# A change to a kernel

A Trainium2 kernel in raw Bass. Each change is traced through the code before it is run; then its result is given, and at the end why.

## The inputs

From the reference program:

~~~python
D_MODEL = 1024
BATCH = 1
SEQ = 512
DEPTH = 1
HEAD_DIM = 64
RWKV_HEADS = 4
RWKV_N = 64
RWKV_W = RWKV_HEADS * RWKV_N
RWKV_DECAY_RANK = 64
RWKV_AAA_RANK = 64
RWKV_GATE_RANK = 128
RWKV_LN_EPS = 64e-5
MLSTM_HEADS = 4
MLSTM_DV = 64
MLSTM_DK = 32
MLSTM_W = MLSTM_HEADS * MLSTM_DV
MLSTM_CONV = 4
MLSTM_CHUNK = 64
GATE_SOFTCAP = 15.0
SWA_Q_HEADS = 4
SWA_KV_HEADS = 2
SWA_WINDOW = 128
SWA_W = SWA_Q_HEADS * HEAD_DIM
SWA_KV_W = SWA_KV_HEADS * HEAD_DIM
FOX_HEADS = 4
FOX_W = FOX_HEADS * HEAD_DIM
ATTN_BLOCK = 128
REL_BUCKETS = 32
REL_MAX_DIST = 128
D_FF = 2816
FFN_CONV = 3
NORM_EPS = 1e-6
RWKV_SPLITS = (RWKV_W, RWKV_W, RWKV_W, RWKV_DECAY_RANK, RWKV_AAA_RANK, RWKV_GATE_RANK)
MLSTM_SPLITS = (2 * MLSTM_HEADS * MLSTM_DK, MLSTM_W, MLSTM_W, MLSTM_HEADS, MLSTM_HEADS)
SWA_SPLITS = (SWA_W, SWA_KV_W, SWA_KV_W)
FOX_SPLITS = (FOX_W, FOX_W, FOX_W, FOX_HEADS)
GROUP_SPLITS = (sum(RWKV_SPLITS), sum(MLSTM_SPLITS), sum(SWA_SPLITS), sum(FOX_SPLITS))
CHUNK = 64
def setup_inputs(seed=0):
    out = dict(first_inputs(seed))
    for name, value in second_inputs(seed + 1).items():
        if name != "x":
            out[name + "_2"] = value
    return out
def setup_inputs(seed=0):
    import zlib
    import numpy as np
    out = dict(_drawn_inputs(seed))
    spreads = {}
    factors = {'rwkv_w_up': 3.314,
     'rwkv_ln_b': 5.078,
     'mlstm_conv_b': 2.866,
     'mlstm_b_i': 8.0,
     'swa_sinks': 8.0,
     'ffn_conv_b': 4.006,
     'ffn1_norm_2': 8.0,
     'mix_norm_2': 3.45,
     'b_a_2': 61.751,
     'gla_out_norm_2': 64.0,
     'ffn2_norm_2': 31.92,
     'final_norm_2': 7.455}
    for name, (base, spread) in spreads.items():
        noise = np.random.default_rng([zlib.crc32(name.encode()), seed]).standard_normal(out[name].shape)
        drawn = base * np.exp(spread * noise) if base else spread * noise
        out[name] = jnp.asarray(drawn.astype(out[name].dtype))
    for name, factor in factors.items():
        out[name] = (out[name] * factor).astype(out[name].dtype)
    return out
~~~

## The kernel

This version passes the check below. Parts that the changes do not touch are left out, as marked.

~~~python
import math
from contextlib import ExitStack
import numpy as np
import concourse.bass as bass
from concourse import mybir
F = mybir.dt.float32
R = mybir.dt.float32r
ALU = mybir.AluOpType
ACT = mybir.ActivationFunctionType
AX = mybir.AxisListType
MUL, ADD, SUB, MAX, MIN = ALU.mult, ALU.add, ALU.subtract, ALU.max, ALU.min
T = 512
NEG = -1.0e30
class Queue:
    def __init__(self, nc, ctx, name):
        self.name = name
        self.sem = ctx.enter_context(nc.semaphore("s_" + name))
        self.items, self.n, self.passed = [], 0, {}
    def wait(self, *points):
        for d in points:
            if isinstance(d, list):
                self.wait(*d)
            elif d is not None and self.passed.get(id(d[0]), 0) < d[1]:
                self.passed[id(d[0])] = d[1]
                self.items.append((None, d[0], d[1]))
    def do(self, fn, *points):
        self.n += 1
        self.put(fn, self.sem, 1, *points)
        return (self.sem, self.n)
    def put(self, fn, sem, by, *points):
        self.wait(*points)
        self.items.append((fn, sem, by))
    def quiet(self, fn, *points):
        self.put(fn, None, 0, *points)
    def dma(self, fn, counter, *points):
        counter.n += 16
        self.put(fn, counter.sem, 16, *points)
        return (counter.sem, counter.n)
    def run(self, eng):
        for fn, sem, by in self.items:
            if fn is None:
                eng.wait_ge(sem, by)
            elif sem is None:
                fn(eng)
            else:
                fn(eng).then_inc(sem, by)
class Counter:
    def __init__(self, nc, ctx, name):
        self.sem, self.n = ctx.enter_context(nc.semaphore("d_" + name)), 0
class Bank:
    def __init__(self, nc, ctx, name):
        self.t = ctx.enter_context(nc.psum_tensor(name, [128, 512], F))
        self.free = None
class Banks:
    def __init__(self, banks):
        self.banks, self.i = banks, 0
    def next(self):
        b = self.banks[self.i % len(self.banks)]
        self.i += 1
        return b
class Prog:
    def __init__(self, nc, ctx):
        self.nc, self.ctx = nc, ctx
        self.pe = Queue(nc, ctx, "pe")
        self.av = Queue(nc, ctx, "act")
        self.dv = Queue(nc, ctx, "dve")
        self.po = Queue(nc, ctx, "pool")
        self.count = 0
    def sb(self, ctx, shape, dt=F):
        self.count += 1
        return ctx.enter_context(self.nc.sbuf_tensor(f"t{self.count}", list(shape), dt))
    def counter(self):
        self.count += 1
        return Counter(self.nc, self.ctx, f"c{self.count}")
    def act(self, out, in_, func, *deps, bias=0.0, scale=1.0, accum=None):
        return self.av.do(lambda e: e.activation(out, in_, func, bias=bias, scale=scale,
                                                 **({} if accum is None else {"accum_out": accum})), *deps)
    def copy(self, out, in_, *deps, q=None):
        if q is None or q is self.av:
            return self.av.do(lambda e: e.activation(out, in_, ACT.Copy), *deps)
        return q.do(lambda e: e.tensor_copy(out, in_), *deps)
    def tt(self, out, a, b, op, *deps, q=None):
        return (q or self.dv).do(lambda e: e.tensor_tensor(out, a, b, op), *deps)
    def ts(self, out, a, s1, s2, op0, op1, *deps, q=None):
        if s2 is None:
            return (q or self.dv).do(lambda e: e.tensor_scalar(out, a, s1, None, op0), *deps)
        return (q or self.dv).do(lambda e: e.tensor_scalar(out, a, s1, s2, op0, op1), *deps)
    def stt(self, out, a, s, b, op0, op1, *deps):
        return self.dv.do(lambda e: e.scalar_tensor_tensor(out=out, in0=a, scalar=s, in1=b, op0=op0, op1=op1), *deps)
    def reduce(self, out, in_, op, *deps):
        return self.dv.do(lambda e: e.tensor_reduce(out, in_, AX.X, op), *deps)
    def recip(self, out, in_, *deps):
        return self.dv.do(lambda e: e.reciprocal(out, in_), *deps)
    def scan(self, out, d0, d1, init, op0, op1, *deps):
        return self.dv.do(lambda e: e.tensor_tensor_scan(out, d0, d1, init, op0, op1), *deps)
    def mset(self, out, v, *deps, q=None):
        return (q or self.po).do(lambda e: e.memset(out, v), *deps)
    def mm(self, out, w, x, start, stop, *deps, last=False):
        fn = lambda e: e.matmul(out, w, x, start=start, stop=stop, skip_group_check=True)
        return self.pe.do(fn, *deps) if last else self.pe.quiet(fn, *deps)
    def tr(self, out, in_, ident, *deps, last=False):
        fn = lambda e: e.transpose(out, in_, ident)
        return self.pe.do(fn, *deps) if last else self.pe.quiet(fn, *deps)
RAW, CUT = 3, 5
class Stream:
    def __init__(self, p, ctx, units):
        sem = lambda n: ctx.enter_context(p.nc.semaphore(n))
        self.p, self.units = p, units
        self.raw = [p.sb(ctx, [128, 1024]) for _ in range(RAW)]
        self.hi = [p.sb(ctx, [128, 512], R) for _ in range(CUT)]
        self.lo = [p.sb(ctx, [128, 512], R) for _ in range(CUT)]
        self.s_load = [sem(f"s_load{n}") for n in range(RAW)]
        self.s_head, self.s_tail, self.s_used = sem("s_head"), sem("s_tail"), sem("s_used")
        self.pieces = [(u, h, min(h + 4, nk) - h) for u, (_, nk) in enumerate(units) for h in range(0, nk, 4)]
        self.cut = self.at = 0
    def loads(self, sp, others):
        cut = np.cumsum([(nk + 3) // 4 for _, nk in self.units])
        for u, (src, nk) in enumerate(self.units):
            if u == 1:
                others(sp)
            if u >= RAW:
                sp.wait_ge(self.s_tail, int(cut[u - RAW]))
            sp.dma_start(self.raw[u % RAW][:, 0:nk * 128], src).then_inc(self.s_load[u % RAW], 16)
        for n in range(min(RAW, len(self.units))):
            sp.wait_ge(self.s_load[n], 16 * len(range(n, len(self.units), RAW)))
    def ahead(self, n):
        for i in range(self.cut, min(self.at + n, len(self.pieces))):
            self.split(i)
            self.cut = i + 1
    def split(self, i):
        u, h, nk = self.pieces[i]
        raw = self.raw[u % RAW][:, h * 128:(h + nk) * 128]
        hi, lo = self.hi[i % CUT][:, 0:nk * 128], self.lo[i % CUT][:, 0:nk * 128]
        self.p.av.put(lambda e: e.activation(hi, raw, ACT.Copy), self.s_head, 1,
                         (self.s_load[u % RAW], 16 * (u // RAW + 1)), (self.s_used, i - CUT + 1))
        self.p.dv.put(lambda e: e.tensor_tensor(lo, raw, hi.bitcast(F), SUB), self.s_tail, 1,
                         (self.s_head, i + 1))
    def product(self, *args):
        g = self.parts(*args)
        while True:
            try:
                next(g)
            except StopIteration as end:
                return end.value
# ... lines 145 to 169 left out
def pipeline(groups):
    groups, live = list(groups), []
    while groups or live:
        if groups:
            live += groups.pop(0)
        for g in list(live):
            try:
                next(g)
            except StopIteration:
                live.remove(g)
        yield
def drive(gens, turns=()):
    live = [[g, n] for g, n in zip(gens, list(turns) + [1] * (len(gens) - len(turns)))]
    while live:
        for item in list(live):
            for _ in range(item[1]):
                try:
                    next(item[0])
                except StopIteration:
                    live.remove(item)
                    break
VEC = ["norm_mix_pre", "norm_mix_post", "norm_ffn_pre", "norm_ffn_post", "rwkv_mu", "rwkv_w0", "rwkv_a0",
# ... lines 192 to 194 left out
WID = {"norm_mix_pre": 8, "norm_mix_post": 8, "norm_ffn_pre": 8, "norm_ffn_post": 8, "rwkv_mu": 8,
# ... lines 196 to 203 left out
NVEC = _at
CST = {"ident": 128, "ones": 128, "bones": 128,
# ... lines 206 to 212 left out
NCST = _at
CA = CPOS["m64"]
CB = CPOS["flip"]
# ... lines 216 to 219 left out
    def put(name, a, off=0):
        c[0:a.shape[0], CPOS[name] + off:CPOS[name] + off + a.shape[1]] = a
# ... lines 222 to 246 left out
def mixer1(p, A, bank, W, pk, cA, col, hH, hL, rB, state, rstd_of, tap):
    ident, ones, bones = (cA[:, CPOS[n]:CPOS[n] + 128] for n in ("ident", "ones", "bones"))
    HALF = [slice(0, 64), slice(64, 128)]
    def four(ap, w=128):
        return ap.rearrange("p (q t) -> p q t", q=4)
    def over(mask, n=4):
        return mask.unsqueeze(1).broadcast_to([128, n, 128])
    def run(xh, xl, fence, scratch, sq, acc):
# ... lines 255 to 265 left out
        C = {n: cb[:, CPOS[n] - CB:CPOS[n] - CB + CST[n]] for n in ("flip", "upS", "upI", "loM", "upM0", "neg",
                                                                      "reset128")}
        zp = [tile(T + 3) for _ in range(2)]
        zpf = [p.mset(t[:, 0:3], 0.0) for t in zp]
        par = tile(16)
        mu = pk[:, POS["rwkv_mu"]:POS["rwkv_mu"] + 8]
# ... lines 272 to 287 left out
        VX = tile(1024)
        PP = tile(1280)
        O = [tile(256) for _ in range(2)]
        TR, UT, hb = tile(), tile(144), tile(1024)
        sm = tile(72)
        Y = {}
# ... lines 294 to 296 left out
        def proj():
            def product():
                b = pb.next()
                m = yield from W.parts(b.t[:, :], 1, xh, xl, b.free)
                if not end:
                    p.rms()
                end["pe"] = m
                return b, m
            def plain(dst, *deps):
                b, m = yield from product()
                b.free = end["rB"] = t = p.tt(dst, b.t[:, :], rB[:, :], MUL, m, state["rB"], *deps)
                return t
            def halves(tiles, *deps):
                b, m = yield from product()
                for a in range(2):
                    t = p.stt(tiles[a][HALF[a], :], b.t[HALF[a], :], 0.125, rB[HALF[a], :], MUL, MUL, m,
                              state["rB"], *deps)
                b.free = end["rB"] = t
                return t
            def padded():
                b, m = yield from product()
                s = slot[0] = 1 - slot[0]
                b.free = end["rB"] = t = p.tt(zp[s][:, 3:], b.t[:, :], rB[:, :], MUL, m, state["rB"], zpf[s])
                return s, t
            def shifted(dst, i):
                s, t = yield from padded()
                a = p.act(dst[:, :], zp[s][:, 3:], ACT.Copy, t, scale=par[:, i:i + 1])
                zpf[s] = t = p.stt(dst[:, :], zp[s][:, 2:T + 2], col("rwkv_mu", i), dst[:, :], MUL, ADD, a)
                return t
# ... lines 326 to 333 left out
            yield
            z0 = [p.mset(sqz[j][a][HALF[1 - a], :], 0.0, q=p.dv) for j in range(2) for a in range(2)][-1]
            for j in range(2):
                tok["sq", j] = [(yield from halves(sqz[j])), z0]
# ... lines 338 to 342 left out
            for n in range(3):
                tok["rkv", 1, n] = yield from shifted(rkv[1][n], 2 * n + 1)
                yield
            z0 = [p.mset(fqz[j][a][HALF[1 - a], :], 0.0, q=p.dv) for j in range(2) for a in range(2)][-1]
            for j in range(2):
                tok["fq", j] = [(yield from halves(fqz[j])), z0]
# ... lines 349 to 376 left out
        P, PT = [sq[0], sq[1]], [acc, PP]
        pfree, tfree = [None, None], [None, None]
        ofree, oset, count = [None, None], [None, None], [0]
        def block(i, h, terms, width, vs, vt, v, dst, sink, *deps):
# ... lines 381 to 401 left out
            pfree[n] = m
            b.free = c = p.copy(PT[n][:, 0:width], b.t[:, 0:width], m, tfree[n], q=p.av if n else p.dv)
            a = e if sink is None else p.tt(s2, s2, s3, ADD, e, e2)
            r = p.recip(s2, s2, a)
# ... lines 406 to 413 left out
        def turn(i, Yp, ys):
            yield
            b = ab.next()
            for c in range(2):
                m = p.tr(b.t[:, 128 * c:128 * c + 128], O[i % 2][:, 128 * c:128 * c + 128], ident, b.free,
                         oset[i % 2], last=c == 1)
            ofree[i % 2] = m
            for c in range(2):
                t = p.copy(Yp[c][:, 128 * i:128 * i + 128], b.t[:, 128 * c:128 * c + 128], m)
            b.free = Y[ys] = Y[ys + 1] = t
        def tokens(src, dst, ready, *deps):
            b = ab.next()
            for n in range(4):
                m = p.tr(b.t[:, 128 * n:128 * n + 128], src[:, 128 * n:128 * n + 128], ident, ready, b.free,
                         last=n == 3)
            b.free = t = dst(m, b)
            return t
        def blocks_of(block_of, Yp, ys):
            groups = []
            for i in range(4):
                for h in (0, 2):
                    groups.append([block_of(i, h), block_of(i, h + 1)])
                    if h == 0 and i:
                        groups[-1].insert(0, turn(i - 1, Yp, ys))
            return pipeline(groups + [[turn(3, Yp, ys)]])
        def attention():
# ... lines 440 to 451 left out
            b.free = t = p.tt(oh[0:4, 384:768], oh[0:4, 384:768], b.t[0:4, 0:384], ADD, m)
            t = p.av.dma(lambda e: e.dma_start(scratch.ap(), oh[0:4, 384:768]), l2, t)
            tfree[1] = t
            while "gates" not in tok:
# ... lines 456 to 470 left out
            yield
            z = p.mset(TR[:, :], 0.0, a, q=p.dv)
            c = p.ts(TR[64:68, :], G2[64:68, :], -1.0, None, MUL, None, z)
            f = p.copy(G2[0:4, :], G2[32:36, :], c, q=p.dv)
            u = p.tt(TR[0:4, :], X[0:4, :], G2[0:4, :], SUB, f)
            g = p.scan(X[0:4, :], TR[0:4, :], TR[0:4, :], 0.0, MAX, MAX, u)
# ... lines 477 to 481 left out
            yield
            tok["UT"] = tokens(TR, lambda m, b: p.copy(UT[:, :].rearrange("p (n c) -> p n c", n=4),
                                                       four(b.t[:, :])[:, :, 0:36], m), tok["TR"])
            H = hb
# ... lines 486 to 491 left out
            SV = VX[:, 0:T]
            vt = tokens(sv, lambda m, b: p.copy(SV, b.t[:, :], m), tok["sv"])
            def swa_block(i, h):
                s0, width = (0, 128) if i == 0 else (128 * (i - 1), 256)
                kv = h // 2
                q = sqz[h % 2][kv][:, 128 * i:128 * i + 128]
                terms = [(q, sk[:, s0:s0 + width], 0, width),
                         (C["flip"], H[:, 256 * h + 256 - width:256 * h + 256], 0, width)]
                return block(i, h, terms, width, range(s0 // 128, i + 1), vt,
                             lambda n: SV[:, 128 * n + 64 * kv:128 * n + 64 * kv + 64],
                             O[i % 2], col("sinks", h), tok["sq", h % 2], tok["sk"], tH)
# ... lines 503 to 507 left out
            FV = VX[:, 0:1024].rearrange("p (n c) -> p n c", n=4)
            for j in range(2):
                vt = tokens(fv[j], lambda m, b, j=j: p.copy(FV[:, :, 128 * j:128 * j + 128], four(b.t[:, :]), m,
                                                         used["swa"]), tok["fv", j])
            def fox_block(i, h):
                j, a = h // 2, h % 2
                width = 128 * (i + 1)
                terms = [(fqz[j][a][:, 128 * i:128 * i + 128], fk[j][:, 0:width], 0, width),
                         (ident[:, 64 + h:65 + h].broadcast_to([128, 128]), TR[:, 0:width], 0, width),
                         (ident, C["neg"], width - 128, width)]
                return block(i, h, terms, width, range(i + 1), vt, lambda n: FV[:, n, 64 * h:64 * h + 64],
                             O[i % 2], None, tok["fq", j], tok["fk", j], tok["TR"])
            yield from blocks_of(fox_block, ysf[2:4], 6)
            used["fox"] = [(q.sem, q.n) for q in (p.pe, p.dv, p.av)]
        def mlstm():
# ... lines 523 to 529 left out
            for h in range(4):
                z = p.mset(mqz[h][:, :], 0.0, used["swa"])
                tq = p.copy(mqz[h][32 * h:32 * h + 32, :], mq[32 * h:32 * h + 32, :], tok["mq"], z)
            o1 = [p.mset(v, 1.0, free0) for v in V4][-1]
            for j in range(2):
                vt = tokens(mv[j], lambda m, b, j=j: [p.copy(
                    V4[n][:, 2 * j:2 * j + 2, 0:64],
                    b.t[:, 128 * n:128 * n + 128].rearrange("p (a c) -> p a c", a=2), m, o1)
                    for n in range(4)][-1], tok["mv", j])
                yield
            OM = hb[:, :].rearrange("p (n c) -> p n c", n=4)
            free = {"E": [free0, free0], "P": free0, "GB": free0, "so": free0}
            pt, g = [None] * 4, [None]
            def spread(h):
                b = mb.next()
                m = p.mm(b.t[:, :], ident[:, 96 + h:97 + h].broadcast_to([128, 128]), TR[:, :], True, True,
                         b.free, tok["TR"], last=True)
                b.free = g[0] = p.copy(GB[:, :], b.t[:, :], m, free["GB"])
                yield
            def keys(h, k):
# ... lines 550 to 562 left out
            def product(h):
# ... lines 564 to 573 left out
                bn = b.t[:, 0:260].rearrange("p (i c) -> p i c", i=4)
                d = p.copy(sm[:, 64:68], bn[:, :, 64], m, free["so"], q=p.dv)
                n = p.ts(sm[:, 68:72], sm[:, 64:68], -1.0, None, MUL, None, d)
                n = p.tt(sm[:, 64:68], sm[:, 64:68], sm[:, 68:72], MAX, n)
# ... lines 578 to 606 left out
                             last=n == 3)
                b.free = Y[2 + j] = p.stt(mo[j][:, :], b.t[:, :], col("mlstm_norm", j), mo[j][:, :], MUL, MUL, m,
                                           tok["mo", j])
        class Set:
            def __init__(self, banks, tiles, small):
                self.banks = banks
                self.tmp, self.Bn = tiles[0:7], tiles[7]
                self.KK, self.RZ = tiles[8:10], tiles[10:12]
                self.Vt, self.Kt, self.Bt, self.NT, self.QB, self.QK = tiles[12:18]
                self.RS, self.SA, self.SS = (small[:, 128 * i:128 * i + 128] for i in range(3))
        S0 = Set([bank[2], bank[3]], tmp + [Bn] + [tile() for _ in range(10)], tile(384))
        spare = [p.nc.alloc_sbuf_tensor_at(f"spare{i}", [128, T], F, offset=p.h_at + 4 * T * i) for i in range(16)]
        S1 = Set([bank[0], bank[1]], spare[0:6] + [zp[0][:, 0:T]] + spare[6:16] + [zp[1][:, 0:T]], rB)
        def rwkv(j, S):
            rb = Banks(S.banks)
            tmp, Bn, KK, RZ, Vt, Kt, Bt = S.tmp, S.Bn, S.KK, S.RZ, S.Vt, S.Kt, S.Bt
            NT, QB, QK, RS, SA, SS = S.NT, S.QB, S.QK, S.RS, S.SA, S.SS
            al = sm[:, 48 + 4 * j:52 + 4 * j]
            if j == 0:
                while ("rkv", 0, 2) not in tok:
                    yield
                for q in (p.pe, p.dv, p.po):
                    q.wait(cbt)
                for q in (p.av, p.dv, p.po):
                    q.wait(fence)
                tok["w"] = p.act(wa[0:64, :], wa[0:64, :], ACT.Tanh, tok["wa"])
                g = p.act(gd[:, :], gd[:, :], ACT.Tanh, tok["gd"], scale=0.5)
                tok["g"] = p.ts(gd[:, :], gd[:, :], 0.5, 0.5, MUL, ADD, g)
            else:
                while "proj" not in used:
                    yield
                for q in (p.av, p.dv, p.po):
                    q.wait(used["proj"])
            w, g = tok["w"], tok["g"]
            zz = [p.mset(t[a][HALF[1 - a], :], 0.0, q=p.dv) for t in (KK, RZ) for a in range(2)][-1]
            old = None
            em = math.exp(-0.5)
            rt, kt, vt = (tok["rkv", j, n] for n in range(3))
            r, k, v = rkv[j]
            a_, Cs, Cc, E, t1, ldt, kk = tmp
            cols = slice(128 * j, 128 * j + 128)
            b = rb.next()
            for n in range(4):
                m = p.tr(b.t[:, 128 * n:128 * n + 128], v[:, 128 * n:128 * n + 128], ident, vt, b.free,
                         last=n == 3)
            vread = m
            b.free = tv = p.copy(Vt[:, :], b.t[:, :], m, old)
            b = rb.next()
            m = p.mm(b.t[:, :], ups[0:64, cols], wa[0:64, :], True, True, w, b.free, last=True)
            b.free = x = p.act(ldt[:, :], b.t[:, :], ACT.Tanh, m, old, scale=0.5, bias=par[:, 8 + j:9 + j])
            yield
            tl = p.ts(ldt[:, :], ldt[:, :], -0.5 * em, -0.5 * em, MUL, ADD, x)
            b = rb.next()
            m = p.mm(b.t[:, :], ups[64:128, cols], wa[64:128, :], True, True, tok["wa"], b.free, last=True)
            b.free = x = p.act(a_[:, :], b.t[:, :], ACT.Tanh, m, old, scale=0.5, bias=par[:, 10 + j:11 + j])
            yield
            ta = p.ts(a_[:, :], a_[:, :], 0.5, 0.5, MUL, ADD, x)
            yield
            x = p.ts(kk[:, :], k[:, :], col("rwkv_k_k", j), None, MUL, None, kt, old)
            y = p.act(t1[:, :], kk[:, :], ACT.Square, x, old)
            yield
            b = rb.next()
            m = p.mm(b.t[:, :], bones, t1[:, :], True, True, y, b.free, last=True)
            b.free = y = p.ts(t1[:, :], b.t[:, :], 1e-24, 2.0 ** 30, MAX, MUL, m)
            y = p.act(t1[:, :], t1[:, :], ACT.Ln, y)
            y = p.act(t1[:, :], t1[:, :], ACT.Exp, y, scale=-0.5)
            yield
            tk = p.stt(kk[:, :], kk[:, :], 2.0 ** 15, t1[:, :], MUL, MUL, y)
            tc = p.scan(Cs[:, :], C["reset128"], ldt[:, :], 0.0, MUL, ADD, tl, old)
            yield
            C4, Cc4 = four(Cs[:, :]), four(Cc[:, :])
            tcc = p.tt(Cc4, C4, C4[:, :, 63:64].broadcast_to([128, 4, 128]), SUB, tc, old)
            x = p.tt(al[:, 0:3], Cc4[:, 0:3, 127], C4[:, 1:4, 63], ADD, tcc, old)
            tal = p.act(al[:, 0:3], al[:, 0:3], ACT.Exp, x)
            x = p.ts(E[:, :], a_[:, :], col("rwkv_k_a", j), par[:, 12 + j:13 + j], MUL, ADD, ta, old)
            tk2 = p.tt(k[:, :], k[:, :], E[:, :], MUL, x, y)
            x = p.stt(t1[:, :], r[:, :], col("rwkv_r_k", j), k[:, :], MUL, MUL, tk2, rt, tk)
            yield
            b = rb.next()
            m = p.mm(b.t[:, :], bones, t1[:, :], True, True, x, b.free, last=True)
            b.free = tv2 = p.tt(v[:, :], b.t[:, :], v[:, :], MUL, m, vread)
            e = p.act(E[:, :], Cc[:, :], ACT.Exp, tcc, tk2)
            yield
            for a in range(2):
                tr_ = p.tt(RZ[a][HALF[a], :], r[HALF[a], :], E[HALF[a], :], MUL, e, zz, old)
            x = p.tt(Cs[:, :], Cc[:, :], ldt[:, :], SUB, tcc, x)
            e = p.act(E[:, :], Cs[:, :], ACT.Exp, x, tr_)
            yield
            for a in range(2):
                tkk = p.tt(KK[a][HALF[a], :], kk[HALF[a], :], E[HALF[a], :], MUL, e, tk, zz, old)
            yield
            e = p.act(E[:, :], Cc[:, :], ACT.Exp, tkk, scale=-1.0)
            yield
            x = p.tt(kk[:, :], kk[:, :], a_[:, :], MUL, tkk, ta)
            tb_ = p.stt(Bn[:, :], kk[:, :], -1.0, E[:, :], MUL, MUL, x, e, old)
            tkt = p.tt(k[:, :], k[:, :], E[:, :], MUL, e, tk2)
            yield
            for src, dst, t in ((k, Kt, tkt), (Bn, Bt, tb_)):
                b = rb.next()
                for n in range(4):
                    m = p.tr(b.t[:, 128 * n:128 * n + 128], src[:, 128 * n:128 * n + 128], ident, t, b.free,
                             last=n == 3)
                b.free = tt_ = p.copy(dst[:, :], b.t[:, :], m, old)
            toks = [tv, tt_, tkk, tr_, tkt, tb_]
            yield
            M, Tm, TT, Z, M0, M1 = tmp[0:6]
            Mo = [M0, M1]
            prepped = [toks, e]
            seq = None
            sdone = None
            for g2 in range(2):
                def masked(lhs, rhs, dst, mask):
                    b = rb.next()
                    for c in range(4):
                        n = slice(256 * g2 + 128 * (c // 2), 256 * g2 + 128 * (c // 2) + 128)
                        m = p.mm(b.t[:, 128 * c:128 * c + 128], lhs(c % 2)[:, n], rhs(c % 2)[:, n], True, True,
                                 b.free, *toks, last=c == 3)
                    b.free = t = p.tt(four(dst[:, :]), four(b.t[:, :]), over(mask), MUL, m, seq, prepped)
                    return t
                kkf, bnf, ktf, rf = (lambda a: KK[a]), (lambda a: Bn), (lambda a: k), (lambda a: RZ[a])
                b = rb.next()
                for c in range(4):
                    n = slice(256 * g2 + 128 * (c // 2), 256 * g2 + 128 * (c // 2) + 128)
                    m = p.mm(b.t[:, 128 * c:128 * c + 128], KK[c % 2][:, n], Bn[:, n], True, True, b.free, *toks,
                             last=c == 3)
                b.free = tM = p.copy(M[:, :], b.t[:, :], m, seq, prepped)
                tT = p.tt(four(Tm[:, :]), four(M[:, :]), over(C["loM"][:, 0:128]), MUL, tM, seq, prepped)
                tT = p.tt(four(Tm[:, :]), four(Tm[:, :]), over(ident), ADD, tT)
                tTT = masked(bnf, kkf, TT, C["upM0"])
                tTT = p.tt(four(TT[:, :]), four(TT[:, :]), over(ident), ADD, tTT)
                yield
                tN = masked(ktf, kkf, NT, C["upS"])
                tB = masked(bnf, rf, QB, C["upI"])
                yield
                tQ = masked(ktf, rf, QK, C["upI"])
                zf, mf = None, [[seq, prepped]] * 2
                for l in range(1, 7):
                    mo_ = Mo[l % 2]
                    tm = p.tt(four(mo_[:, :]), four(M[:, :]), over(C["loM"][:, 128 * l:128 * l + 128]), MUL, tM,
                              mf[l % 2], q=p.po)
                    b = rb.next()
                    for c in range(4):
                        s = slice(128 * c, 128 * c + 128)
                        m = p.mm(b.t[:, s], mo_[:, s], TT[:, s], True, True, b.free, tm, tTT, last=c == 3)
                    mf[l % 2] = m
                    b.free = tz = p.copy(Z[:, :], b.t[:, :], m, zf, seq, prepped)
                    yield
                    b = rb.next()
                    for c in range(4):
                        s = slice(128 * c, 128 * c + 128)
                        m = p.mm(b.t[:, s], Tm[:, s], Z[:, s], True, True, b.free, tz, tT, last=c == 3)
                    if l < 6:
                        b2 = rb.next()
                        for c in range(4):
                            s = slice(128 * c, 128 * c + 128)
                            m2 = p.mm(b2.t[:, s], Z[:, s], Tm[:, s], True, True, b2.free, last=c == 3)
                        zf = m2
                    b.free = tTT = p.tt(TT[:, :], TT[:, :], b.t[:, :], ADD, m)
                    if l < 6:
                        b2.free = tT = p.tt(Tm[:, :], Tm[:, :], b2.t[:, :], ADD, m2)
                    yield
                for nn in range(2):
                    n = 2 * g2 + nn
                    ns = slice(128 * n, 128 * n + 128)
                    q = [slice(128 * (2 * nn + a), 128 * (2 * nn + a) + 128) for a in range(2)]
                    b = rb.next()
                    for a in range(2):
                        o = b.t[:, 64 * a:64 * a + 64]
                        if n:
                            p.mm(o, KK[a][:, ns], SS[:, 64 * a:64 * a + 64], True, False, b.free, sdone)
                        m = p.mm(o, NT[:, q[a]], Vt[:, 128 * n + 64 * a:128 * n + 64 * a + 64], n == 0, True,
                                 b.free, tN, last=a == 1)
                    b.free = t = p.copy(RS[:, :], b.t[:, 0:128], m)
                    yield
                    b = rb.next()
                    for a in range(2):
                        m = p.mm(b.t[:, 64 * a:64 * a + 64], TT[:, q[a]], RS[:, 64 * a:64 * a + 64], True, True,
                                 b.free, t, tTT, last=a == 1)
                    b.free = ts_ = p.copy(SA[:, :], b.t[:, 0:128], m, seq)
                    yield
                    if n < 3:
                        b = rb.next()
                        o = b.t[:, 0:128]
                        p.mm(o, Kt[:, ns], Vt[:, ns], True, False, b.free)
                        if n:
                            p.mm(o, ident, SS[:, :], False, False)
                        m = p.mm(o, Bt[:, ns], SA[:, :], False, True, ts_, last=True)
                        snew = (b, m)
                    by = rb.next()
                    for a in range(2):
                        o = by.t[HALF[a], 0:128]
                        hs = slice(64 * a, 64 * a + 64)
                        if n:
                            p.mm(o, SS[:, hs], RZ[a][:, ns], True, False, by.free)
                        p.mm(o, Vt[:, 128 * n + 64 * a:128 * n + 64 * a + 64], QK[:, q[a]], n == 0, False,
                             by.free, tQ)
                        m = p.mm(o, SA[:, hs], QB[:, q[a]], False, True, tB, ts_, last=a == 1)
                    if n < 3:
                        b, ms_ = snew
                        b.free = sdone = p.ts(SS[:, :], b.t[:, 0:128], al[:, n:n + 1], None, MUL, None, ms_, m,
                                              tal)
                    by.free = ty = p.copy(r[:, ns], by.t[:, 0:128], m, tr_)
                    seq = m
                    yield
                tok["y", j, g2] = rb, ty, tv2
            if j == 1:
                used["S1"] = [seq, ty]
        def finish(j, g2, S):
            while ("y", j, g2) not in tok:
                yield
            rb, ty, tv2 = tok["y", j, g2]
            cs = slice(256 * g2, 256 * g2 + 256)
            y, c1, v = rkv[j][0][:, cs], S.tmp[6][:, cs], rkv[j][2][:, cs]
            b = rb.next()
            m = p.mm(b.t[:, 0:256], bones, y, True, True, ty, b.free, last=True)
            b.free = t = p.stt(y, b.t[:, 0:256], -1.0 / 64, y, MUL, ADD, m)
            yield
            s = p.act(c1, y, ACT.Square, t)
            yield
            b = rb.next()
            m = p.mm(b.t[:, 0:256], bones, c1, True, True, s, b.free, last=True)
            b.free, x = rstd_of(b.t[:, 0:256], 1.0 / 64, p.eps[:, 1:2], c1, m, s)
            yield
            x = p.tt(y, y, c1, MUL, x)
            x = p.ts(y, y, col("rwkv_ln_w", j), col("rwkv_ln_b", j), MUL, ADD, x)
            x = p.tt(y, y, v, ADD, x, tv2)
            yield
            b = rb.next()
            m = p.mm(b.t[:, 0:256], ups[:, 256 + 128 * j:384 + 128 * j], gd[:, cs], True, True, tok["g"], b.free,
                     last=True)
            b.free = x = p.tt(y, b.t[:, 0:256], y, MUL, m, x)
            if g2 == 1:
                Y[j] = x
            else:
                tok["half", j] = x
        def splits():
            while "S1" not in used or "fox" not in used or any(k not in Y for k in (0, 2, 3)):
                yield
            src = [rkv[0][0], rkv[1][0], mo[0], mo[1]] + ysf
            for k, y in enumerate((0, 2, 3, 4, 5, 6, 7)):
                hl[k] = split_tile(p, hH, hL, k, src[y][:, :], Y[y], used["S1"])
            for g2 in range(2):
                while ("half", 1) not in tok or (g2 == 1 and 1 not in Y):
                    yield
                cs = slice(256 * g2, 256 * g2 + 256)
                a = p.copy(hH[7][:, cs], src[1][:, cs], Y[1] if g2 else tok["half", 1])
                hl[7] = p.tt(hL[7][:, cs], src[1][:, cs], hH[7][:, cs].bitcast(F), SUB, a)
            state["rB_read"] = Y[1]
        drive([proj(), rwkv(0, S0), attention(), rwkv(1, S1), mlstm()] +
              [finish(j, g2, S) for j, S in ((0, S0), (1, S1)) for g2 in range(2)] + [splits()], [3])
        p.tap_y("y1", [rkv[0][0], rkv[1][0], mo[0], mo[1]] + ysf, [Y[k] for k in range(8)])
        ctx.close()
        return hl
    return run
def split_tile(p, hH, hL, k, src, *deps):
    a = p.copy(hH[k][:, :], src, *deps)
    return p.tt(hL[k][:, :], src, hH[k][:, :].bitcast(F), SUB, a)
def mixer2(p, A, bank, W, pk, cA, col, hH, hL, rB, state, rstd_of, tap):
    ident, ones = (cA[:, CPOS[n]:CPOS[n] + 128] for n in ("ident", "ones"))
    def run(xh, xl):
        ctx = ExitStack()
        tile = lambda w=T: p.sb(ctx, [128, w])
        m64 = tile(64)
        reset = tile(T)
        wa = tile(256)
        ld = p.counter()
        p.av.dma(lambda e: e.dma_start(m64[:, :], A["cst"][:, CPOS["m64"]:CPOS["m64"] + 64]), ld, state.get("x_pe"))
        p.av.dma(lambda e: e.dma_start(reset[:, :], A["cst"][:, CPOS["reset64"]:CPOS["reset64"] + T]), ld)
        small = p.av.dma(lambda e: e.dma_start(wa[0:16, :], A["w_a2_2"]), ld)
        z = [tile() for _ in range(13)]
        zt = [None] * 13
        Y = z[9:13] + [tile() for _ in range(4)]
        Yt = [None] * 8
        cu = [tile(T + 2) for _ in range(2)]
        cg, cb = [tile() for _ in range(2)], [tile() for _ in range(2)]
        zero = [p.mset(c[:, 0:2], 0.0, state.get("x_pe")) for c in cu]
        pb = Banks([bank[0], bank[1]])
        end = {}
        def proj():
            def one(dst, *deps):
                b = pb.next()
                m = yield from W.parts(b.t[:, :], 1, xh, xl, b.free)
                if not end:
                    p.rms()
                b.free = t = p.tt(dst, b.t[:, :], rB[:, :], MUL, m, state["rB"], *deps)
                end["pe"], end["rB"] = m, t
                return t
            for i in range(13):
                t = yield from one(z[i][:, :])
                yield
                zt[i] = t
            for h in range(4):
                zt[9 + h] = p.act(g[h][:, :], g[h][:, :], ACT.Silu, zt[9 + h])
            end["silu"] = True
            last = [None, None]
            for i in range(4):
                s = i % 2
                tu = yield from one(cu[s][:, 2:], zero[s], last[s])
                yield
                tc = yield from one(cg[s][:, :])
# ... lines 907 to 922 left out
        B = [tile() for _ in range(2)]
        D = [tile() for _ in range(2)]
        E = [tile() for _ in range(2)]
        QX, QH = ([[tile() for _ in range(2)] for _ in range(2)] for _ in range(2))
        KH = k
        KX = [tile(2048) for _ in range(2)]
        PT = [tile(1024) for _ in range(2)]
        KT = [[tile() for _ in range(2)] for _ in range(2)]
        VT = [tile(), v[0], v[1], v[2]]
        S = KX
        dec = tile(16)
        def clear():
            kz = [p.mset(t[:, :], 0.0, state.get("x_pe")) for t in KX]
            for j in range(2):
                for a in range(2):
                    o = slice(64 - 64 * a, 128 - 64 * a)
                    for t in (QX, QH, KT):
                        zpad = p.mset(t[j][a][o, :], 0.0, state.get("x_pe"), q=p.dv)
                zpad = p.mset(PT[j][:, :], 0.0, state.get("x_pe"), q=p.dv)
            tok.update(kz=kz, zpad=zpad)
        def rates(j):
# ... lines 944 to 962 left out
        def keys(j):
# ... lines 964 to 972 left out
            def decay(n, a0, a1, clamp):
                d = p.tt(D4 if n == 0 else D[j][:, 0:8 * n].rearrange("p (c t) -> p c t", c=8), a0, a1, SUB,
                         Bt[j], dfree[j])
                w = T if n == 0 else 8 * n
                if clamp:
                    d = p.ts(D[j][:, 0:w], D[j][:, 0:w], 1280.0, None, MIN, None, d)
                yield
                e = dfree[j] = p.act(E[j][:, 0:w], D[j][:, 0:w], ACT.Exp, d, efree[j], scale=1.0 / 16)
                yield
                return e
# ... lines 983 to 1019 left out
            for a in range(2):
                r = slice(64 * a, 64 * a + 64)
                b.free = t = p.copy(KT[j][a][r, :], b.t[r, :], m)
            ktt[j] = t
        vtt = [None] * 4
        st = [[None] * 8 for _ in range(2)]
        def values():
            for h in range(4):
                while zt[5 + h] is None:
                    yield
                b = gb.next()
                for n in range(4):
                    m = p.tr(b.t[:, 128 * n:128 * n + 128], v[h][:, 128 * n:128 * n + 128], ident, zt[5 + h],
                             b.free, last=n == 3)
                b.free = vtt[h] = p.copy(VT[h][:, :], b.t[:, :], m)
                yield
        def states(j):
# ... lines 1037 to 1039 left out
            for c0 in (0, 4):
# ... lines 1041 to 1049 left out
                for c in range(c0, min(c0 + 4, 7)):
                    inc = b.t[:, 128 * (c - c0):128 * (c - c0) + 128]
                    new = S[j][:, 128 * (c + 1):128 * (c + 1) + 128]
                    if c == 0:
                        st[j][1] = p.copy(new, inc, m, q=p.dv)
                    else:
                        st[j][c + 1] = p.stt(new, S[j][:, 128 * c:128 * c + 128],
# ... lines 1057 to 1096 left out
def build(nc, A, out, stages=(1, 2, 3, 4, 5, 6), taps=None):
    with ExitStack() as ctx:
        p = Prog(nc, ctx)
        bank = [Bank(nc, ctx, f"bank{i}") for i in range(8)]
        def units_of(w, ks):
            n, _, k, _ = w.shape
            res = []
            for c in range(n):
                for k0 in range(0, k, ks):
                    k1 = min(k0 + ks, k)
                    res.append((w[c, :, k0:k1, :].rearrange("p k c -> p (k c)"), k1 - k0))
            return res
        def pairs(a, b):
            return [x for ab in zip(a, b) for x in ab]
# ... lines 1111 to 1129 left out
        scratch = nc.dram_tensor("bias_rows", (4, 384), F)
# ... lines 1131 to 1133 left out
        W = Stream(p, ctx, units)
# ... lines 1135 to 1138 left out
        def load_x(sp):
            for k in range(8):
                sp.dma_start(first[k][:, :], A["xt"][k * 128:(k + 1) * 128, :]).then_inc(ldx[k].sem, 16)
        xtok = [(c.sem, 16) for c in ldx]
        def col(name, i=0, r=slice(0, 128)):
            return pk[r, POS[name] + i:POS[name] + i + 1]
        for q in (p.dv, p.av, p.po, p.pe):
            q.wait(have)
        p.mset(eps[:, 0:1], 1e-6)
        p.av.wait(p.mset(eps[:, 1:2], 64e-5))
        state = {"rB": None, "h": [None] * 8, "acc": None, "sq": [None, None], "rbank": None}
        rR = []
        def square_in(k, src, *deps):
            q, sum_, last = (p.dv, acc2, "acc2") if k % 2 else (p.po, acc, "acc")
            if k < 2:
                a = state[last] = p.act(sum_[:, :], src, ACT.Square, state.get("acc_read"), *deps)
                return a
            s = sq[k % 2]
            a = p.act(s[:, :], src, ACT.Square, state["sq"][k % 2], *deps)
            state[last] = state["sq"][k % 2] = p.tt(sum_[:, :], sum_[:, :], s[:, :], ADD, a, state[last], q=q)
            return a
        def rstd_of(psum, mean, eps_, dst, ready, old):
            a = p.act(dst, psum, ACT.Ln, ready, old, scale=mean, bias=eps_)
            return a, p.act(dst, dst, ACT.Exp, a, scale=-0.5)
        def finish_norm(b):
            p.act(eps[:, 2:3], eps[:, 0:1], ACT.Ln)
            p.mm(b.t[:, :], ones, acc[:, :], True, False, state["acc"], b.free)
            m = p.mm(b.t[:, :], ones, acc2[:, :], False, True, state["acc2"], last=True)
            state["acc_read"] = m
            b.free, state["rB"] = rstd_of(b.t[:, :], 1.0 / 1024, eps[:, 0:1], rB[:, :], m, state.get("rB_read"))
        def head(k, gain):
            return p.act(hH[k][:, :], xt[k][:, :], ACT.Copy, xtok[k], state["h"][k], scale=col(gain, k))
        def tail(k, gain, a):
            return p.stt(hL[k][:, :], xt[k][:, :], col(gain, k), hH[k][:, :].bitcast(F), MUL, SUB, a)
        def pre_norm(gain, b):
            for k in range(8):
                if made[k] is None:
                    made[k] = tail(k, gain, head(k, gain))
            for k in range(8):
                if not squared[k]:
                    square_in(k, xt[k][:, :], xtok[k])
            p.rms = lambda: finish_norm(b)
            hl = list(made)
            made[:], squared[:] = [None] * 8, [False] * 8
            return [hH[k][:, :] for k in range(8)], [(hL[k][:, :], hl[k]) for k in range(8)]
        made, squared = [None] * 8, [False] * 8
        def ffn(gain, conv, half, post, then):
            xh, xl = pre_norm(gain, bank[7])
            with ExitStack() as fx:
# ... lines 1188 to 1194 left out
                uu = [p.sb(tx, [128, T]) for _ in range(2)]
                zero = [p.mset(g[:, 0:off], 0.0, state.get("x_pe")) for g in ga] if conv else [None, None]
                last = [[None] * 3, [None] * 3]
                for f in range(22):
# ... lines 1199 to 1219 left out
                    tf = p.tt(u[:, :], u[:, :], c[:, :], MUL, tu, t4, q=p.po)
                    th = p.copy(fH[f][:, :], u[:, :], tf)
                    tl = p.tt(fL[f][:, :], u[:, :], fH[f][:, :].bitcast(F), SUB, th, q=p.po)
                    last[s][1], last[s][2] = tf, tl
# ... lines 1224 to 1248 left out
        def add_post(then, y, yt, b):
            finish_norm(b)
            heads = []
            for n in range(8):
                a = p.tt(y[n][:, :], y[n][:, :], rB[:, :], MUL, yt[n], state["rB"])
                xtok[n] = p.tt(xt[n][:, :], xt[n][:, :], y[n][:, :], ADD, a, xtok[n], q=p.dv if n % 4 == 0 else p.po)
                heads.append(head(n, then))
                if n:
                    made[n - 1] = tail(n - 1, then, heads[n - 1])
            made[7] = tail(7, then, heads[7])
            state["rB_read"] = a
# ... lines 1260 to 1279 left out
        def done_all():
            return [(q.sem, q.n) for q in (p.pe, p.av, p.dv, p.po)]
        def tap(name, ap, tok):
            if taps is not None and name in taps:
                p.av.dma(lambda e: e.dma_start(taps[name], ap), p.counter(), tok)
        def tap_y(name, Y, Yt):
            if taps is not None and name in taps:
                tapc = p.counter()
                for k in range(8):
                    if Yt[k] is not None:
                        tok = p.av.dma(lambda e, k=k: e.dma_start(taps[name][k * 128:(k + 1) * 128, :], Y[k][:, :]),
                                       tapc, Yt[k])
                for q in (p.pe, p.av, p.dv, p.po):
                    q.wait(tok)
# ... lines 1294 to 1343 left out
def blocks(w, columns=None):
    import numpy as np
    w = np.asarray(w)
    if columns is not None:
        wide = np.zeros((w.shape[0], len(columns)), w.dtype)
        at = np.array([i for i, c in enumerate(columns) if c >= 0])
        wide[:, at] = w[:, [c for c in columns if c >= 0]]
        w = wide
    k, n = w.shape
    return np.ascontiguousarray(w.reshape(k // 128, 128, n // 128, 128).transpose(2, 1, 0, 3))
def columns_1():
    def block(*starts, w=64):
        return [i for s in starts for i in range(s, s + w)]
    b, c, d = 1024, 1024 + 776, 1024 + 776 + 512
    gates = [-1] * 128
    for h in range(4):
        gates[h] = b + 768 + h
        gates[32 + h] = b + 772 + h
        gates[64 + h] = d + 768 + h
    return (block(768, 896, 0, 256, 512, w=128) + gates + block(c, c + 128, c + 64, c + 192)
            + block(c + 256, c + 384, w=128) + block(128, 384, 640, w=128) + block(d, w=768) + block(b, w=768))
def columns_2():
    cols = [1536 + i for i in range(16)] + [-1] * 112 + list(range(0, 1536))
    for i in range(4):
        for base in (1552, 2576, 2064):
            cols += list(range(base + 128 * i, base + 128 * i + 128))
    return cols
# ... lines 1371 to 1374 left out
    def put(name, a):
        a = np.asarray(a).reshape(-1, 128).T
        vec[:, POS[name]:POS[name] + a.shape[1]] = a
# ... lines 1378 to 1398 left out
def kernel(**inputs):
# ... lines 1400 to 1405 left out
    for name, a in arrays(inputs).items():
        data[f"in_{name}"] = a
        A[name] = nc.dram_tensor(f"in_{name}", a.shape, _mybir.dt.from_np(a.dtype), kind="ExternalInput").ap()
    out = nc.dram_tensor("out_xt", (1024, 512), _mybir.dt.float32, kind="ExternalOutput").ap()
# ... lines 1410 to 1413 left out
~~~

## The check

Each version is built for the chip and then run in the instruction-level simulator with its race detector on. The run must end, and the outputs must be finite and agree with the reference within bounds. A version can fail by a data race, a semaphore race, a deadlock, NaN or inf, wrong values, a read of memory that it has not written, or a refusal by the build. The simulator fills memory that was never written with NaN and refuses most reads of bytes that still belong to an earlier tile.

## Change 1, to the kernel above

~~~diff
--- before.py
+++ after.py
@@ -744,26 +744,34 @@
                     mo_ = Mo[l % 2]
                     tm = p.tt(four(mo_[:, :]), four(M[:, :]), over(C["loM"][:, 128 * l:128 * l + 128]), MUL, tM,
                               mf[l % 2], q=p.po)
+                    ev, od = (lambda ap, two=two, w=2 ** l: ap.rearrange(
+                        "p (n two w) -> p n two w", two=2, w=w)[:, :, two, :] for two in range(2))
+                    whole = lambda ap, w=2 ** l: ap.rearrange("p (n w) -> p n w", w=w)
+                    if l < 6:
+                        tz0 = p.mset(ev(Z[:, 0:T]), 0.0, zf, seq, prepped)
                     b = rb.next()
                     for c in range(4):
                         s = slice(128 * c, 128 * c + 128)
-                        m = p.mm(b.t[:, s], mo_[:, s], TT[:, s], True, True, b.free, tm, tTT, last=c == 3)
+                        m = p.mm(whole(b.t[:, 64 * c:64 * c + 64]), mo_[:, s], od(TT[:, s]), True, True, b.free, tm,
+                                 tTT, last=c == 3)
                     mf[l % 2] = m
-                    b.free = tz = p.copy(Z[:, :], b.t[:, :], m, zf, seq, prepped)
+                    b.free = tz = p.copy(od(Z[:, 0:T]), whole(b.t[:, 0:256]), m, zf, seq, prepped)
                     yield
                     b = rb.next()
                     for c in range(4):
                         s = slice(128 * c, 128 * c + 128)
-                        m = p.mm(b.t[:, s], Tm[:, s], Z[:, s], True, True, b.free, tz, tT, last=c == 3)
+                        m = p.mm(whole(b.t[:, 64 * c:64 * c + 64]), Tm[:, s], od(Z[:, s]), True, True, b.free, tz,
+                                 tT, last=c == 3)
                     if l < 6:
                         b2 = rb.next()
                         for c in range(4):
                             s = slice(128 * c, 128 * c + 128)
-                            m2 = p.mm(b2.t[:, s], Z[:, s], Tm[:, s], True, True, b2.free, last=c == 3)
+                            m2 = p.mm(whole(b2.t[:, 64 * c:64 * c + 64]), Z[:, s], ev(Tm[:, s]), True, True, b2.free,
+                                      tz0, last=c == 3)
                         zf = m2
-                    b.free = tTT = p.tt(TT[:, :], TT[:, :], b.t[:, :], ADD, m)
+                    b.free = tTT = p.tt(od(TT[:, :]), od(TT[:, :]), whole(b.t[:, 0:256]), ADD, m)
                     if l < 6:
-                        b2.free = tT = p.tt(Tm[:, :], Tm[:, :], b2.t[:, :], ADD, m2)
+                        b2.free = tT = p.tt(ev(Tm[:, :]), ev(Tm[:, :]), whole(b2.t[:, 0:256]), ADD, m2)
                     yield
                 for nn in range(2):
                     n = 2 * g2 + nn
~~~

### Trace

1. The hunk, in order, all inside `for l in range(1, 7)` of `rwkv`:
 - New lambdas `ev`, `od` (even or odd blocks of width w = 2**l) and `whole` (contiguous columns cut into blocks of w).
 - For l < 6, a new Pool `mset` zeroes `ev(Z[:, 0:T])` with points `zf, seq, prepped`; its token is `tz0`.
 - The first matmuls stream `od(TT[:, s])`, 64 columns a piece, into `b.t[:, 64c:64c+64]`.
 - The ACT copy writes only `od(Z)` from bank columns 0:256.
 - The second matmuls stream `od(Z[:, s])` into 64 columns.
 - The third (l < 6) stream `ev(Tm[:, s])` with stationary `Z[:, s]`, and also wait on `tz0`.
 - The DVE adds touch only `od(TT)` and `ev(Tm)`.

2. Do the lambdas bind correctly? `ev, od = (lambda ap, two=two, w=2 ** l: ... for two in range(2))` is a generator yielding two lambdas. The defaults are evaluated on each iteration, so `ev` has two=0, `od` has two=1, and both keep the current w. The outer `w = tok["w"]` is shadowed only by the parameter. `Prog.mm`, `copy` and `tt` receive finished operands before their own lambdas are stored, so nothing is rebound late.

3. Shapes. At l = 1, w = 2: `od(TT[:, s])` is [128, 32, 2], and `whole(b.t[:, 0:64])` is [128, 32, 2]. At l = 3, w = 8: both are [128, 8, 8]. At l = 6, w = 64: both are [128, 1, 64]. Over the full tile, `od(Z[:, 0:T])` is [128, 256/w, w], which equals `whole(b.t[:, 0:256])`. Chunk c starts at block c·64/w in both views, so packed bank columns 64c.. go back to chunk c's odd blocks. The last chunk occupies columns 192:256, all within one 2 KiB bank.

4. Is dropping half the columns of the first product exact? `M` has output partition t (from `KK`) and column s (from `Bn`). The base is `Tm = I + M*loM[0]`, with `TT` its transpose. This is the doubling inverse: before level l, `Tm` is block diagonal with blocks of 2**l, and the mask of level l must keep t in an odd block and s in its even sibling. The constants that fill `loM` are left out; the use of level 0 with an identity base and six more levels up to 128 gives this structure. The product is Z[s,c] = sum over t of mo[t,s]·TT[t,c]. With t odd and `TT` block diagonal, c lies in an odd block. Even columns were therefore zero before, and `od` is the right half.

5. Second product: out[r,c] = sum over s of Tm[s,r]·Z[s,c]. Its columns c are those of Z, hence odd. Adding it to `od(TT)` leaves out only zero additions. At l = 1 columns 2,3,6,7 change; at l = 6 columns 64..127 of each chunk change.

6. Third product: out[c,r] = sum over s of Z[s,c]·Tm[s,r]. Z is non-zero only for s in even blocks, so r is even, and `ev(Tm)` is the right half. Here Z is stationary with all 128 columns. Its even columns become output partitions c even, which must receive zero. Stale data there would corrupt `Tm`. The memset supplies those zeros, and `tz0` is among the points of the m2 group. `tz` was already waited on by the same PE queue for the second product. At l = 6 there is no memset, yet only `od(Z)` is read, so the stale half is harmless.

7. Could the memset overwrite Z too early? Z is `tmp[3]`, earlier named `E`. At g2 = 0, l = 1, `zf` and `seq` are None and `prepped` holds `toks` and `e`: the last writer of E is `e`, its readers are `tb_` and `tkt`, and both are in `toks`. At l = 2 the points include `zf` = m2 of l = 1, issued after the second product. The Trainium skill's TensorE page says MATMULs complete in program order, so both readers are finished. At g2 = 1, l = 1, `zf` is None again but `seq` is a later PE token than the l = 6 read of Z. For j = 1, Z is `spare[3]`, and Pool passes `q.wait(used["proj"])` before. The overwrite question closes on `zf, seq, prepped`.

8. Writes crossing levels: even blocks at l = 2 include columns 2,3, written by ACT at l = 1. Pool waits on m2(1), and PE had waited on `tz`(1), so the chain holds. Odd blocks at l = 2 include columns 4,5, zeroed by Pool at l = 1. ACT's copy waits on `zf` = m2(1), which waited on `tz0`(1). The l = 6 copy waits on m2(5) likewise.

9. Within one level, is the memset ordered with ACT's copy? The copy waits for m, and m waits for `tm`, which precedes the memset on Pool; `tz0` is not among its points. The two writes may run together, as may the second product's `od(Z)` read. Their bytes are disjoint: at l = 1 columns 0,1 against 2,3, in 8-byte runs. A real overlap does not exist. Only a checker that takes strided operands as one span would complain, and nothing printed shows that.

10. In-place updates. `tTT` waits on m, after which all reads of TT by this level's first product are complete; the first product had waited on the previous `tTT`, so the DVE read-after-write passes through PE. `tT` waits on m2, behind the second product's wait on the previous `tT`. The `Tm` add follows both PE readers. After the loop `TT[:, q[a]]` is read whole under the final `tTT`; its even-block values came from earlier levels, each reached by a PE wait.

11. PSUM. Every product has start and stop True, and nothing accumulates across calls. Clearing a bank's bits keeps the other chunks' data. Columns 0:256 are all written before they are read. Bank alternation and the `b.free` and `b2.free` points are unchanged, so no engine reads a bank during a PE write.

12. Legality and deadlock. Pool writes SBUF only, fp32, along free-dimension steps. ACT and DVE write fp32 with partitions from dim 0. The matmul outputs are contiguous 64-column fp32 runs; the moving operand is a two-level free pattern. For Pool, the memset at l waits on m2(l-1), which needs memset(l-1), earlier in the same queue. All points name work already issued, so no cycle forms. Semaphore counts come from `do`, which adds one for the memset. No new space is taken.

13. Weighing: no fault follows from the printed lines. The riskiest access is the stationary read of all of Z by the third product, closed by `tz0` in its points and by the memset's `zf, seq, prepped`. The remaining doubts are the interleaved concurrent writes of step 9 and builder acceptance of the 3-D matmul operands. The forecast is a pass.

Verdict before the run: it passes the check (chance of passing: 86 in 100).

### Result

The version passed the check.

## Why change 1 passed

A near version failed with a data race:

~~~text
RaceCondition: Single-core race (core 0)
WRITE(t4) without proper synchronization with prior op WRITE(spare3_52) which is Pool instruction #84, but this WRITE is only synchronized with Pool instructions through #83.
Prior Instruction I-14718 :  PL Memset wait:S[s_pe]>=281 out=[dt.float32@spare3_52_set:[[512, 128], [128, 4], [1, 64]]] mode=Const constant=0  update:S[s_pool]++1
Current Instruction I-12719 : ACT Activation out=[dt.float32r@t4_set:[[512, 128], [1, 512]]] in=[dt.float32@t105_set:[[512, 128], [1, 512]], 0, 1, 0] func=ActivationFunctionType.Copy  update:S[s_act]++1
~~~

From that version to this one:

~~~diff
--- before.py
+++ after.py
@@ -748,5 +748,6 @@
                         "p (n two w) -> p n two w", two=2, w=w)[:, :, two, :] for two in range(2))
                     whole = lambda ap, w=2 ** l: ap.rearrange("p (n w) -> p n w", w=w)
-                    tz0 = p.mset(ev(Z[:, 0:T]), 0.0, zf, seq, prepped)
+                    if l < 6:
+                        tz0 = p.mset(ev(Z[:, 0:T]), 0.0, zf, seq, prepped)
                     b = rb.next()
                     for c in range(4):
~~~

At levels 1 to 5 the third product reads all of `Z` as stationary, so the new Pool memset must land first. `tz0` among that product's points orders it. Each such memset is therefore followed by a PE matmul that waits on it, and the closing `used["S1"] = [seq, ty]` covers it when the memory under `spare3` changes owner.

At l = 6 no third product exists. In the near version the memset ran there too, and no product had its `tz0` among its points. The message shows it: the Pool Memset on `spare3_52` with pattern `[128, 4], [1, 64]` has blocks of 64, so l = 6. It is Pool instruction #84, while the ACT Copy into `t4` is synchronized only through #83. #83 is likely the `tm` product just before it, which the first product waits on. The ACT write is likely the `hH` copy in `split_tile`, since `spare` is placed at `p.h_at` and `splits` waits on `used["S1"]`.

The line `if l < 6:` before the memset removes the write whose token was among no product's points. The values do not need it, because level 6 reads only `od(Z)`.

The deciding rule is in the message: a write over reused bytes must be synchronized with the earlier write. A token of another engine, like the two in `used["S1"]`, covers only Pool work that its own engine had waited for, directly or through a chain of waits.

The trace in hindsight. The forecast was right. Steps 6 and 8 decided it: `tz0` is awaited by the third product, and the level 6 copy follows it through `zf`. The gap is that step 6 treated the missing memset at l = 6 only as a matter of values, "the stale half is harmless". No step followed the bytes of `spare[3]` to the later writes into `hH`, where an unawaited memset races. Step 4 rested on the left-out contents of `loM`; the pass supports the block structure it assumed. The pass also settles, for the simulator and the build, the doubts of step 9 over interleaved strided writes and of step 13 over the 3-D matmul operands. Neither was run on a chip.

To carry over. When a loop gains a write on another engine, check that every trip's write has a waiter, above all the last trip where the reader is skipped, and follow its buffer to the next owner of those bytes.
